# A change to a kernel

A Trainium2 kernel in Tile. Each change is traced through the code before it is run; then its result is given, and at the end why.

## The inputs

From the reference program:

~~~python
D_MODEL = 1024
BATCH = 1
SEQ = 2048
DEPTH = 1
CHUNK = 64
Q_BLOCK = 128
HEAD_DIM = 64
N_DIFF_HEADS = 4
DIFF_V_DIM = 2 * HEAD_DIM
N_SB_HEADS = 8
DIFF_WIDTH = N_DIFF_HEADS * DIFF_V_DIM
SB_WIDTH = N_SB_HEADS * HEAD_DIM
MIX_WIDTH = DIFF_WIDTH + SB_WIDTH
DIFF_QK_WIDTH = N_DIFF_HEADS * 2 * HEAD_DIM
IN_SPLITS = (DIFF_QK_WIDTH, 2 * DIFF_QK_WIDTH, 2 * DIFF_QK_WIDTH + DIFF_WIDTH,
             2 * DIFF_QK_WIDTH + DIFF_WIDTH + SB_WIDTH,
             2 * DIFF_QK_WIDTH + DIFF_WIDTH + 2 * SB_WIDTH)
IN_WIDTH = 2 * DIFF_QK_WIDTH + DIFF_WIDTH + 3 * SB_WIDTH
D_FF = 4 * D_MODEL
EPS = 1e-6
NEG_INF = -1e30
kernel_name = "hymba_diffattn_stickbreak_sqrelu_block"
_first_inputs = setup_inputs
_narrow_inputs = setup_inputs
_drawn_inputs = setup_inputs
def setup_inputs(seed: int = 0) -> dict:
    key = jax.random.key(seed)
    ks = jax.random.split(key, 16)
    f32 = jnp.float32
    def nrm(k, shape, scale):
        return jax.random.normal(k, shape, f32) * scale
    return {
        "x": nrm(ks[0], (BATCH, SEQ, D_MODEL), 1.0),
        "norm1_g": 1.0 + nrm(ks[1], (DEPTH, D_MODEL), 0.02),
        "w_in": nrm(ks[2], (DEPTH, D_MODEL, IN_WIDTH), D_MODEL ** -0.5),
        "lambda_q1": nrm(ks[3], (DEPTH, HEAD_DIM), 0.1),
        "lambda_k1": nrm(ks[4], (DEPTH, HEAD_DIM), 0.1),
        "lambda_q2": nrm(ks[5], (DEPTH, HEAD_DIM), 0.1),
        "lambda_k2": nrm(ks[6], (DEPTH, HEAD_DIM), 0.1),
        "diff_subln_g": 1.0 + nrm(ks[7], (DEPTH, DIFF_V_DIM), 0.02),
        "sb_norm_g": 1.0 + nrm(ks[8], (DEPTH, HEAD_DIM), 0.02),
        "w_out": nrm(ks[9], (DEPTH, MIX_WIDTH, D_MODEL), MIX_WIDTH ** -0.5),
        "norm2_g": 1.0 + nrm(ks[10], (DEPTH, D_MODEL), 0.02),
        "w_up": nrm(ks[11], (DEPTH, D_MODEL, D_FF), D_MODEL ** -0.5),
        "w_down": nrm(ks[12], (DEPTH, D_FF, D_MODEL), D_FF ** -0.5),
        "final_norm_g": 1.0 + nrm(ks[13], (D_MODEL,), 0.02),
    }
def setup_inputs(seed=0):
    import zlib
    import numpy as np
    out = dict(_first_inputs(seed))
    spreads = {}
    factors = {'lambda_q1': 4.432,
     'lambda_k1': 3.215,
     'lambda_q2': 8.0,
     'diff_subln_g': 5.95,
     'sb_norm_g': 5.28,
     'norm2_g': 3.766,
     'final_norm_g': 2.733}
    for name, (base, spread) in spreads.items():
        noise = np.random.default_rng([zlib.crc32(name.encode()), seed]).standard_normal(out[name].shape)
        drawn = base * np.exp(spread * noise) if base else spread * noise
        out[name] = __import__('jax').numpy.asarray(drawn.astype(out[name].dtype))
    for name, factor in factors.items():
        out[name] = (out[name] * factor).astype(out[name].dtype)
    return out
def setup_inputs(seed=0):
    out = dict(_narrow_inputs(seed))
    wider = {'lambda_q2': 12.0, 'diff_subln_g': 4.01, 'sb_norm_g': 4.01, 'final_norm_g': 3.07}
    for name, times in wider.items():
        mean = out[name].mean()
        out[name] = (mean + times * (out[name] - mean)).astype(out[name].dtype)
    return out
def setup_inputs(seed=0):
    import zlib
    import numpy as np
    out = dict(_drawn_inputs(seed))
    spreads = {}
    factors = {'lambda_q2': 8.0}
    for name, (base, spread) in spreads.items():
        noise = np.random.default_rng([zlib.crc32(name.encode()), seed]).standard_normal(out[name].shape)
        drawn = base * np.exp(spread * noise) if base else spread * noise
        out[name] = __import__('jax').numpy.asarray(drawn.astype(out[name].dtype))
    for name, factor in factors.items():
        out[name] = (out[name] * factor).astype(out[name].dtype)
    return out
~~~

## The kernel

This version passes the check below. Parts that the changes do not touch are left out, as marked.

~~~python
import math
from contextlib import ExitStack
import concourse.bass as bass
import concourse.tile as tile
from concourse import mybir
from concourse._compat import with_exitstack
from concourse.masks import make_identity
F32 = mybir.dt.float32
F32R = mybir.dt.float32r
BF16 = mybir.dt.bfloat16
AF = mybir.ActivationFunctionType
ALU = mybir.AluOpType
PSUM = bass.MemoryType.PSUM
DRAM = bass.MemoryType.DRAM
P = 128
S = 2048
D = 1024
DB = D // P
DFF = 4096
TW = 512
NT = S // TW
NG = 8
NDIFF = 4
NHEADS = 12
EPS = 1e-6
LAMBDA_INIT = 0.8 - 0.6 * math.exp(-0.0)
BIG = 1.0e30
FW = 2
HW = 1024
TLS = False
WLOOK = 2
SLOOK = 2
WRB = 3
WPB = 2
XSG = 5
VD = 4
VDEF = 4
BAL = 1
CW = 1024
RW = "tile"
LAG = 3
ATB = 4
KB = 4
VB = 5
PSS = 2
PST = 3
PSO = 1
PSP = 2
ROWB = 6
TMPB = 5
LA_D = 1
LA_S = 3
MARG = 0.3
DEL_D = 0.6
DEL_S = 0.1
ALR = 0
MSD = 24
def f32(ap):
    return ap.bitcast(F32)
@with_exitstack
def hybrid_block(ctx, tc, xT, n1g, w_in, lq1, lk1, lq2, lk2, subg, sbg, w_out, n2g, w_up, w_down, fg, outT):
    nc = tc.nc
    PE, V, A, G = nc.tensor, nc.vector, nc.scalar, nc.gpsimd
    const = ctx.enter_context(tc.tile_pool(name="const", bufs=1))
    dram = ctx.enter_context(tc.tile_pool(name="dram", bufs=1, space=DRAM))
    small = ctx.enter_context(tc.tile_pool(name="small", bufs=6))
    ident = const.tile([P, P], F32, name="ident")
    make_identity(nc, ident)
    identb = const.tile([P, P], BF16, name="identb")
    ones = const.tile([P, P], F32, name="ones")
    G.memset(ones, 1.0)
    sel = const.tile([P, 4], F32, name="sel")
    G.memset(sel, 0.0)
# ... lines 74 to 76 left out
    selr = const.tile([P, 4], F32R, name="selr")
    V.tensor_copy(selr, sel)
    def load_vec(src, name, shape):
        t = const.tile(shape, F32, name=name)
        nc.sync.dma_start(t, src)
        return t
    g1t = load_vec(n1g, "g1t", [P, DB])
    g2t = const.tile([P, DB], F32, name="g2t")
    gft = const.tile([P, DB], F32, name="gft")
    gain_d = const.tile([P, 1], F32, name="gain_d")
    gain_s = const.tile([P, 1], F32, name="gain_s")
    neg_lam = const.tile([P, 1], F32, name="neg_lam")
    def late_consts():
# ... lines 90 to 92 left out
        V.tensor_scalar(out=gain_d, in0=gain_d, scalar1=1.0 - LAMBDA_INIT, scalar2=None, op0=ALU.mult)
        nc.sync.dma_start(gain_s[0:64], sbg)
        nc.sync.dma_start(gain_s[64:128], sbg)
        le = const.tile([P, 2], F32, name="le")
        for n, (qv, kv_) in enumerate(((lq1, lk1), (lq2, lk2))):
            qt = small.tile([P, 64], F32, name="lqt", bufs=1)
            kt = small.tile([P, 64], F32, name="lkt", bufs=1)
# ... lines 100 to 103 left out
        A.activation(out=le, in_=le, func=AF.Exp)
        V.tensor_tensor(out=neg_lam, in0=le[:, 1:2], in1=le[:, 0:1], op=ALU.subtract)
        V.tensor_scalar(out=neg_lam, in0=neg_lam, scalar1=-LAMBDA_INIT, scalar2=None, op0=ALU.add)
    k_scr = [[dram.tile([P, 1024], F32, name=f"ks{t}_{g}") for g in range(NG)] for t in range(NT - 1)]
    v_scr = [[dram.tile([P, 1024], F32, name=f"vs{t}_{g}") for g in range(NG)] for t in range(NT - 1)]
    o_scr = [[dram.tile([P, TW], F32, name=f"os{t}_{g}") for g in range(NG)] for t in range(NT)]
    ms_scr = [dram.tile([NHEADS, TW], F32, name=f"ms{t}") for t in range(NT)]
    l_scr = [[dram.tile([TW], F32, name=f"ls{t}_{g}") for g in range(NDIFF)] for t in range(NT)]
    r_scr = [dram.tile([NHEADS, TW], F32, name=f"rs{t}") for t in range(NT)]
    h_scr = [[dram.tile([P, TW], F32, name=f"hs{t}_{d}") for d in range(DB)] for t in range(NT)]
    wrp = ctx.enter_context(tc.tile_pool(name="wrp", bufs=WRB))
    wp = ctx.enter_context(tc.tile_pool(name="wp", bufs=WPB))
    xp = ctx.enter_context(tc.tile_pool(name="xp", bufs=1))
    bcp = ctx.enter_context(tc.tile_pool(name="bcp", bufs=1))
    tpa = ctx.enter_context(tc.tile_pool(name="tpa", bufs=TMPB))
    ps_p = ctx.enter_context(tc.tile_pool(name="ps_p", bufs=PSP, space=PSUM))
    sqs0 = bcp.tile([P, TW], F32, name="sqs0")
    rb2 = []
    def rsqrt(v, n, p=P):
        s = small.tile([P, 64], F32, name="rs_s", bufs=1)[:p, :n]
        r = small.tile([P, 64], F32, name="rs_r", bufs=1)[:p, :n]
        t = small.tile([P, 64], F32, name="rs_t", bufs=1)[:p, :n]
        A.activation(out=s, in_=v, func=AF.Sqrt)
        V.reciprocal(out=r, in_=s)
        V.tensor_tensor(out=t, in0=r, in1=r, op=ALU.mult)
        V.tensor_tensor(out=t, in0=t, in1=v, op=ALU.mult)
        V.tensor_scalar(out=t, in0=t, scalar1=-0.5, scalar2=1.5, op0=ALU.mult, op1=ALU.add)
        V.tensor_tensor(out=r, in0=r, in1=t, op=ALU.mult)
        return r
    def rstd_rows(sq, out, dg, pool=None, tag="pp"):
        nb = TW // P
        pool = pool or ps_p
        ps = pool.tile([P, TW], F32, tag=tag, name="ps_sum")
        for b in range(nb):
            PE.matmul(ps[:, b:b + 1], lhsT=sq[:, b * P:(b + 1) * P], rhs=ones[:, 0:1], start=True, stop=True)
        v = small.tile([P, nb], F32, name="rs_v")
        V.tensor_scalar(out=v, in0=ps[:, 0:nb], scalar1=1.0 / D, scalar2=EPS, op0=ALU.mult, op1=ALU.add)
        r = rsqrt(v, nb)
        for b in range(nb):
            V.tensor_scalar(out=dg[:, b * P:(b + 1) * P], in0=ident, scalar1=r[:, b:b + 1], scalar2=None, op0=ALU.mult)
        yield
        ps2 = pool.tile([P, TW], F32, tag=tag, name="ps_bc")
        PE.matmul(ps2, lhsT=ones, rhs=dg, start=True, stop=True)
        A.copy(out, ps2)
    light = [A]
    def copy(out, in_):
        if light[0] is A:
            A.copy(out, in_)
        else:
            V.tensor_copy(out, in_)
    def subtract(out, in0, in1):
        (G if light[0] is A else V).tensor_tensor(out=out, in0=in0, in1=in1, op=ALU.subtract)
    def load_w(src, pool, tag, parts=1):
        wr = wrp.tile([P, D], F32, tag="wr", name="wr")
        if len(src.shape) == 3:
            src = src.rearrange("p a c -> p (a c)")
        n = D // parts
        for c in range(0, D, n):
            nc.sync.dma_start(wr[:, c:c + n], src[:, c:c + n])
        return wr, pool, tag, n
    def split_w(wr, pool, tag, n):
        wh = pool.tile([P, D], F32R, tag=tag + "h", name=tag + "h")
        wl = pool.tile([P, D], F32R, tag=tag + "l", name=tag + "l")
        for c in range(0, D, n):
            copy(wh[:, c:c + n], wr[:, c:c + n])
            G.tensor_tensor(out=wl[:, c:c + n], in0=wr[:, c:c + n], in1=f32(wh[:, c:c + n]), op=ALU.subtract)
        return wh, wl
    def cols(g):
        return (4 + g, g, 8 + g) if g < NDIFF else (12 + g, 8 + g, 16 + g)
    w_srcs = [w_in[c] for _ in range(NT) for g in range(NG) for c in cols(g)]
    w_srcs += [w_out[d] for _ in range(NT) for d in range(DB)]
    w_srcs += [w_up[f] for _ in range(S // HW) for f in range(DFF // P)]
    w_got, w_raw = [], []
    w_next = [0]
    def next_w():
        while len(w_raw) < WLOOK and w_next[0] < len(w_srcs):
            w_raw.append(load_w(w_srcs[w_next[0]], wp, "w"))
            w_next[0] += 1
        while len(w_got) < SLOOK and w_raw:
            w_got.append(split_w(*w_raw.pop(0)))
        return w_got.pop(0)
    def mm3(ps, w, cs, xh, xl, start, stop):
        wh, wl = w
        PE.matmul(ps, lhsT=wh[:, cs], rhs=xh, start=start, stop=False)
        PE.matmul(ps, lhsT=wh[:, cs], rhs=xl, start=False, stop=False)
        PE.matmul(ps, lhsT=wl[:, cs], rhs=xh, start=False, stop=stop)
    def blk(d):
        return slice(d * P, (d + 1) * P)
    later = []
    def defer(fn, steps):
        later.append([steps, fn])
    def tick():
        for it in list(later):
            it[0] -= 1
            if it[0] <= 0:
                later.remove(it)
                it[1]()
    def flush():
        while later:
            later.pop(0)[1]()
    def run_later(gen, steps):
        def go():
            if next(gen, 0) != 0:
                defer(go, steps)
        defer(go, steps)
    def out_proj(T, mixed, sqs):
        for g in range(NG):
            rb = tpa.tile([P, TW], F32, tag="tmp", name="rb")
            if g < NDIFF:
                nc.sync.dma_start(rb, r_scr[T][g:g + 1, :].to_broadcast([P, TW]))
            else:
                h0 = 4 + 2 * (g - 4)
                nc.sync.dma_start(rb[0:64], r_scr[T][h0:h0 + 1, :].to_broadcast([64, TW]))
                nc.sync.dma_start(rb[64:128], r_scr[T][h0 + 1:h0 + 2, :].to_broadcast([64, TW]))
            ot = tpa.tile([P, TW], F32, tag="tmp", name="om")
            nc.sync.dma_start(ot, o_scr[T][g])
            gain = gain_d if g < NDIFF else gain_s
            V.scalar_tensor_tensor(out=ot, in0=ot, scalar=gain[:, 0:1], in1=rb, op0=ALU.mult, op1=ALU.mult)
            mh, ml = mixed(g)
            A.copy(mh, ot)
            V.tensor_tensor(out=ml, in0=ot, in1=f32(mh), op=ALU.subtract)
            if g == 0:
                ms = []
            ms.append((mh, ml))
            yield
        for d in range(DB):
            w = next_w()
            xr = tpa.tile([P, TW], F32, tag="tmp", name="xr")
            nc.sync.dma_start(xr, xT[blk(d), T * TW:(T + 1) * TW])
            ps = ps_p.tile([P, TW], F32, tag="pp", name="ps_h")
            for g in range(NG):
                mm3(ps, w, blk(g), ms[g][0], ms[g][1], g == 0, g == NG - 1)
                yield
            V.tensor_tensor(out=xr, in0=ps, in1=xr, op=ALU.add)
            nc.sync.dma_start(h_scr[T][d], xr)
            if d == 0:
                A.activation(out=sqs, in_=xr, func=AF.Square)
            else:
                sq = tpa.tile([P, TW], F32, tag="tmp", name="sq")
                A.activation(out=sq, in_=xr, func=AF.Square)
                V.tensor_tensor(out=sqs, in0=sqs, in1=sq, op=ALU.add)
        yield
        if T > 0:
            run_later(rstd_rows(sqs, rb2[T], tpa.tile([P, TW], F32, tag="tmp", name="dg")), 3)
    def head_stats(T):
        v = small.tile([96, 64], F32, name="msv", bufs=1)
        l = small.tile([96, 64], F32, name="msl", bufs=1)
        G.memset(l, 1.0)
        nc.sync.dma_start(v, ms_scr[T].rearrange("h (b t) -> (h b) t", t=64))
        for g in range(NDIFF):
            nc.sync.dma_start(l[8 * g:8 * g + 8], l_scr[T][g].rearrange("(b t) -> b t", t=64))
        V.tensor_tensor(out=l, in0=l, in1=l, op=ALU.mult)
        V.scalar_tensor_tensor(out=v, in0=l, scalar=EPS, in1=v, op0=ALU.mult, op1=ALU.add)
        r = rsqrt(v, 64, 96)
        nc.sync.dma_start(r_scr[T].rearrange("h (b t) -> (h b) t", t=64), r)
    def xtiles(n):
        return (xp.tile([P, TW], F32R, tag=f"xh{n}", name=f"xh{n}"),
                xp.tile([P, TW], F32R, tag=f"xl{n}", name=f"xl{n}"))
    with ExitStack() as pa:
        acon = pa.enter_context(tc.tile_pool(name="acon", bufs=1))
        qp = pa.enter_context(tc.tile_pool(name="qp", bufs=2))
        kp = pa.enter_context(tc.tile_pool(name="kp", bufs=KB))
        vp = pa.enter_context(tc.tile_pool(name="vp", bufs=VB))
        rowp = pa.enter_context(tc.tile_pool(name="rowp", bufs=ROWB))
        atp = pa.enter_context(tc.tile_pool(name="atp", bufs=ATB))
        ap_ = pa.enter_context(tc.tile_pool(name="ap", bufs=2))
        ps_s = pa.enter_context(tc.tile_pool(name="ps_s", bufs=PSS, space=PSUM))
        ps_t = pa.enter_context(tc.tile_pool(name="ps_t", bufs=PST, space=PSUM))
        ps_o = pa.enter_context(tc.tile_pool(name="ps_o", bufs=PSO, space=PSUM))
        base = acon.tile([P, S], F32, name="base")
        maskb = acon.tile([P, P], BF16, name="maskb")
        G.iota(base, pattern=[[-1, S]], base=S - P, channel_multiplier=1, allow_small_or_imprecise_dtypes=True)
        def attention_consts():
            V.tensor_copy(identb, ident)
            A.activation(out=base, in_=base, func=AF.Abs)
            G.memset(base[0:64, S - 64:S], BIG)
            G.memset(maskb, 0.0)
            G.affine_select(out=maskb, in_=maskb, compare_op=ALU.is_gt, fill=-BIG, base=0, pattern=[[-1, P]],
                            channel_multiplier=1)
        rbx, xs = {}, {}
        q2t, qlt, kt, vt = {}, {}, {}, {}
        def x_stats(T, tiles=None):
            rbx[T] = ap_.tile([P, TW], F32, tag="rbx", name="rbx")
            sqs = sqs0
            for d in range(DB):
                if tiles is None:
                    raw = tpa.tile([P, TW], F32, tag="tmp", name="xraw")
                    nc.sync.dma_start(raw, xT[blk(d), T * TW:(T + 1) * TW])
                else:
                    raw = tiles[d]
                sq = sqs if d == 0 else tpa.tile([P, TW], F32, tag="tmp", name="sq")
                if tiles is not None and d % 2 == 0:
                    G.tensor_tensor(out=sq, in0=raw, in1=raw, op=ALU.mult)
                else:
                    A.activation(out=sq, in_=raw, func=AF.Square)
                if d > 0:
                    V.tensor_tensor(out=sqs, in0=sqs, in1=sq, op=ALU.add)
                yield
            yield from rstd_rows(sqs, rbx[T], tpa.tile([P, TW], F32, tag="tmp", name="dg"), ps_t, "pt")
        first_stats = []
        v_left = {}
        def load_x(T):
            raws = {}
            rows = [rowp.tile([P, 2064], F32, tag="row", name="xrow") for _ in range(2)] if T == 0 else None
            stats = x_stats(0, raws) if T == 0 else None
            for d in range(DB):
                if T == 0:
                    raw = raws[d] = rows[d // 4][:, (d % 4) * TW:(d % 4 + 1) * TW]
                else:
                    raw = tpa.tile([P, TW], F32, tag="tmp", name="xraw")
                nc.sync.dma_start(raw, xT[blk(d), T * TW:(T + 1) * TW])
                h, lo = xs[d] = xtiles(d)
                A.activation(out=h, in_=raw, func=AF.Copy, scale=g1t[:, d:d + 1])
                V.scalar_tensor_tensor(out=lo, in0=raw, scalar=g1t[:, d:d + 1], in1=f32(h), op0=ALU.mult, op1=ALU.subtract)
                if T == 0:
                    next(stats)
            if T == 0:
                first_stats.append(stats)
        def project(T, g):
            diff = g < NDIFF
# ... lines 324 to 330 left out
            kk = kp.tile([P, 1024], F32R, tag="k", name="k")
            vv = vp.tile([P, 1024], F32R, tag="v", name="v")
            kt[T, g, T], vt[T, g, T] = kk, vv
            for t in (range(T) if diff else range(T - 1, -1, -1)):
                for tt, pool, scr, nm in ((kt, kp, k_scr, "k"), (vt, vp, v_scr, "v")):
                    k2 = pool.tile([P, 1024], F32R, tag=nm, name=nm)
                    nc.sync.dma_start(f32(k2), scr[t][g])
                    tt[T, g, t] = k2
            q2 = qp.tile([P, 2, TW], F32R, tag="q2", name="q2")
            ql = qp.tile([P, TW], F32R, tag="ql", name="ql")
# ... lines 341 to 359 left out
            for n in range(3):
# ... lines 361 to 364 left out
                ps = ps_p.tile([P, TW], F32, tag="pp", name="ps_proj")
# ... lines 366 to 385 left out
        def values_of(T, g):
            fn = v_left.pop((T, g), None)
            if fn is not None:
                fn()
        def scaled(T, ps, by):
            tmp = tpa.tile([P, TW], F32, tag="tmp", name="pj")
            if by == 1.0:
                V.tensor_tensor(out=tmp, in0=ps, in1=rbx[T], op=ALU.mult)
            else:
                V.scalar_tensor_tensor(out=tmp, in0=ps, scalar=by, in1=rbx[T], op0=ALU.mult, op1=ALU.mult)
            return tmp
        def transpose_v(T, g, vv, vf):
            pt = ps_t.tile([P, TW], F32, tag="pt", name="ps_vt")
# ... lines 399 to 412 left out
        def scores(T, g, m, qb, c, n, diag):
            kv = kt[T, g, c]
            q2, ql = q2t[T, g], qlt[T, g]
            ps = ps_s.tile([P, TW], F32, tag="ps", name="ps_sc")
            r = slice(64 * m, 64 * m + 64)
            PE.matmul(ps[:, :n], lhsT=q2[:, m, blk(qb)], rhs=kv[:, m * TW:m * TW + n], start=True, stop=False)
            PE.matmul(ps[:, :n], lhsT=ql[r, blk(qb)], rhs=kv[r, m * TW:m * TW + n], start=False, stop=not diag)
            if diag:
                PE.matmul(ps[:, n - P:n], lhsT=identb, rhs=maskb, start=False, stop=True)
            return ps
        todo = []
        def weigh(T, g, po, kbs, getter, diff, m, last_kb, first, last, done):
            values_of(T, g)
            for n0 in range(0, len(kbs), 2):
                part = kbs[n0:n0 + 2]
                pt = ps_t.tile([P, TW], F32, tag="pt", name="ps_at")
# ... lines 429 to 435 left out
                ah = atp.tile([P, TW], F32R, tag="ah", name="ah")
                al = atp.tile([P, TW], F32R, tag="al", name="al")
# ... lines 438 to 467 left out
        def finish(T, g, j, ot):
            tok = j * 256
            nc.sync.dma_start(o_scr[T][g][:, tok:tok + 256], ot)
            sq = ap_.tile([P, 256], F32, tag="osq", name="osq", bufs=1)
            sh = ap_.tile([P, 256], F32R, tag="osh", name="osh", bufs=1)
            sl = ap_.tile([P, 256], F32R, tag="osl", name="osl", bufs=1)
# ... lines 474 to 477 left out
            def sums():
                ps = ps_p.tile([P, TW], F32, tag="pp", name="ps_ms")
                PE.matmul(ps[0:2, 0:256], lhsT=s2, rhs=sh, start=True, stop=False)
                PE.matmul(ps[0:2, 0:256], lhsT=s2, rhs=sl, start=False, stop=True)
                ms = ap_.tile([P, 256], F32, tag="osq", name="ms", bufs=1)
                V.tensor_copy(ms[0:nh], ps[0:nh, 0:256])
                nc.sync.dma_start(ms_scr[T][h0:h0 + nh, tok:tok + 256], ms[0:nh])
                if g == NG - 1 and j == 1:
                    head_stats(T)
            defer(sums, MSD)
        def next_po():
            return ps_o.tile([P, 2 * P], F32, tag="po", name="po")
        def diff_stages(T, g):
            slope = 2.0 ** (-2 * (g + 1))
            lsum = []
            def stage(j):
                atts = []
                def scores_of():
                    if j == 0:
                        lsum.append(small.tile([P, TW // P], F32, tag="lsum", name="lsum", bufs=2))
                    for qq in range(2):
# ... lines 499 to 501 left out
                        mn = small.tile([P, 2, NT], F32, tag="mn", name="mn")
                        l = small.tile([P, 1], F32, tag="l", name="l")
                        rows = []
                        order = [T] + list(range(T))
                        for m in range(2):
                            row = rowp.tile([P, 2064], F32, tag="row", name="row")
# ... lines 508 to 519 left out
                        r = small.tile([P, 1], F32, tag="r", name="r")
                        V.reciprocal(out=r, in_=l)
                        c2 = small.tile([P, 1], F32, tag="c2", name="c2")
# ... lines 523 to 531 left out
                def weigh_of():
                    last_kb = 4 * T + 2 * j + 1
                    mine = {}
                    def done():
                        ot = ap_.tile([P, 2 * P], F32, tag="ot", name="ot")
                        A.copy(ot, mine["po"])
                        finish(T, g, j, ot)
                    yield from weigh(T, g, mine, list(range(last_kb + 1)), lambda qq, kb: atts[qq][:, blk(kb)],
                                     True, 0, last_kb, True, True, done)
# ... lines 541 to 543 left out
        def sb_stages(T, g):
            out = []
            state = {}
            def stage(j, m, c):
                last_kb = 4 * T + 2 * j + 1
                mine = {}
                def scores_of():
                    row = rowp.tile([P, 2064], F32, tag="row", name="row")
# ... lines 552 to 571 left out
                def weigh_of():
                    tv = mine["tv"]
                    hi_kb = last_kb if c == T else 4 * c + 3
                    def done():
                        if c > 0:
                            return
                        if m == 0:
                            state["ot"] = ap_.tile([P, 2 * P], F32, tag="ot", name="ot")
                        po, ot = state[j, m, "po"]["po"], state["ot"]
                        tmp = ap_.tile([P, 2 * P], F32, tag="osq", name="otmp", bufs=1)
# ... lines 582 to 591 left out
        units = [(T, g) for T in range(NT) for g in range(NG)]
        stages = []
        for u, (T, g) in enumerate(units):
# ... lines 595 to 617 left out
        cum = [0.0]
        for x in steps:
            cum.append(cum[-1] + x[2])
        fills = [project(T, g) for T, g in units]
        fills.append(out_proj(0, xtiles, sqs0))
        start = [cum[first_S[u]] for u in range(len(units))] + [cum[-1]]
        for _ in fills[0]:
            pass
        fu = 1
        done_f = 0.0
        gens = {}
        NF = 27.0
        for e, (k, is_s, _) in enumerate(steps):
            u = stages[k][0]
            if is_s and first_S[u] == e:
                while fu <= u:
                    for _ in fills[fu]:
                        tick()
                    fu += 1
                    done_f = 0.0
            light[0] = A if stages[k][1] or not BAL else V
            if (k, is_s) not in gens:
                gens[k, is_s] = stages[k][2 if is_s else 3]()
            next(gens[k, is_s], 0)
            tick()
            if fu < len(fills):
                a0, a1 = start[fu - 1], start[fu] * (1 - MARG) + start[fu - 1] * MARG
                want = NF * (cum[e + 1] - a0) / max(1e-6, a1 - a0)
                while fu < len(fills) and done_f < want:
                    if next(fills[fu], 0) == 0:
                        fu += 1
                        done_f = 0.0
                        break
                    tick()
                    done_f += 1.0
            last_of = e + 1 == len(steps) or not any(x[0] == k and x[1] == is_s for x in steps[e + 1:e + 60])
            if last_of:
                for _ in gens[k, is_s]:
                    tick()
        light[0] = A
        while todo:
            todo.pop(0)()
        flush()
        for f in fills[fu:]:
            for _ in f:
                tick()
        flush()
    with ExitStack() as pb:
        hp = pb.enter_context(tc.tile_pool(name="hp", bufs=1, reuse_waits=RW))
        rb2 += [hp.tile([P, TW], F32, name=f"rb2_{t}") for t in range(NT)]
        NH = S // HW
        NTH = HW // TW
        NCH = DFF // (FW * P)
        ps_d = pb.enter_context(tc.tile_pool(name="ps_d", bufs=4, space=PSUM))
        def hp_tiles(n):
            return (hp.tile([P, TW], F32R, tag=f"hh{n}", name=f"hh{n}"),
                    hp.tile([P, TW], F32R, tag=f"hl{n}", name=f"hl{n}"))
        def prep(H, t, out):
            for d in range(DB):
                raw = tpa.tile([P, TW], F32, tag="tmp", name="hraw")
                nc.sync.dma_start(raw, h_scr[H * NTH + t][d])
                h, lo = (hp_tiles if t == 0 else xtiles)(d)
                A.activation(out=h, in_=raw, func=AF.Copy, scale=g2t[:, d:d + 1])
                V.scalar_tensor_tensor(out=lo, in0=raw, scalar=g2t[:, d:d + 1], in1=f32(h), op0=ALU.mult, op1=ALU.subtract)
                out[t, d] = h, lo
                yield
        hs = {}
        with ExitStack() as pm:
            mp = pm.enter_context(tc.tile_pool(name="mp", bufs=1, reuse_waits=RW))
            def mtiles(g):
                return (mp.tile([P, TW], F32R, tag=f"mh{g}", name="mh"),
                        mp.tile([P, TW], F32R, tag=f"ml{g}", name="ml"))
            run_later(rstd_rows(sqs0, rb2[0], tpa.tile([P, TW], F32, tag="tmp", name="dg")), 3)
            gens = [out_proj(T, mtiles if T % 2 else xtiles, mp.tile([P, TW], F32, tag="sqs", name="sqs", bufs=2)) for T in range(1, NT)]
            for _ in range(NG):
                next(gens[0])
            for n, gen in enumerate(gens):
                if n + 1 < len(gens):
                    for k, _ in enumerate(gen):
                        tick()
                        if k >= 12 and k % 6 == 0 and k < 12 + 6 * NG:
                            next(gens[n + 1])
                else:
                    side = prep(0, 0, hs)
                    for _ in gen:
                        tick()
                        next(side, 0)
                    for _ in side:
                        pass
            flush()
        bp = pb.enter_context(tc.tile_pool(name="bp", bufs=2, reuse_waits=RW))
        accs = {}
        def load_acc(H):
            for t in range(NTH):
                for d in range(DB):
                    a = hp.tile([P, TW], F32, tag=f"acc{t}_{d}", name="acc")
                    nc.sync.dma_start(a, h_scr[H * NTH + t][d])
                    accs[H, t, d] = a
        def final(H, t):
            T = H * NTH + t
            sqs = bp.tile([P, TW], F32, tag="fs", name="sqs")
            for d in range(DB):
                a = accs[H, t, d]
                if d == 0:
                    A.activation(out=sqs, in_=a, func=AF.Square)
                else:
                    sq = tpa.tile([P, TW], F32, tag="tmp", name="sq")
                    A.activation(out=sq, in_=a, func=AF.Square)
                    V.tensor_tensor(out=sqs, in0=sqs, in1=sq, op=ALU.add)
                yield
            rb3 = bp.tile([P, TW], F32, tag="rb3", name="rb3", bufs=1)
            yield
            yield from rstd_rows(sqs, rb3, tpa.tile([P, TW], F32, tag="tmp", name="dg"))
            for d in range(DB):
                a = accs[H, t, d]
                V.scalar_tensor_tensor(out=a, in0=a, scalar=gft[:, d:d + 1], in1=rb3, op0=ALU.mult, op1=ALU.mult)
                nc.sync.dma_start(outT[blk(d), T * TW:(T + 1) * TW], a)
                yield
        def chain(*gens):
            for g in gens:
                yield from g
        def down_w(c):
            return [split_w(*load_w(w_down[blk(c * FW + f), :], bp, "d")) for f in range(FW)]
        def up(H, us):
            for f in range(FW):
                w = next_w()
                for t in range(NTH):
                    ps = ps_p.tile([P, TW], F32, tag="pp", name="ps_u")
                    for d in range(DB):
                        mm3(ps, w, blk(d), hs[t, d][0], hs[t, d][1], d == 0, d == DB - 1)
                    u = tpa.tile([P, TW], F32, tag="tmp", name="u")
                    V.scalar_tensor_tensor(out=u, in0=ps, scalar=0.0, in1=rb2[H * NTH + t], op0=ALU.max, op1=ALU.mult)
                    G.tensor_tensor(out=u, in0=u, in1=u, op=ALU.mult)
                    uh = bp.tile([P, TW], F32R, tag="uh", name="uh", bufs=6)
                    ul = bp.tile([P, TW], F32R, tag="ul", name="ul", bufs=6)
                    A.copy(uh, u)
                    V.tensor_tensor(out=ul, in0=u, in1=f32(uh), op=ALU.subtract)
                    us[t, f] = (uh, ul)
                    yield
        def down(H, ws, us):
            for t in range(NTH):
                for d in range(DB):
                    ps = ps_d.tile([P, TW], F32, tag="pd", name="ps_d")
                    for f in range(FW):
                        mm3(ps, ws[f], blk(d), us[t, f][0], us[t, f][1], f == 0, f == FW - 1)
                    a = accs[H, t, d]
                    V.tensor_tensor(out=a, in0=ps, in1=a, op=ALU.add)
                    yield
        side = chain(prep(0, 1, hs))
        for _ in side:
            pass
        for H in range(NH):
            for c in range(NCH):
                us = {}
                wd = down_w(c)
                if c == 0:
                    load_acc(H)
                for _ in up(H, us):
                    for _ in range(10 if c == 0 else 2):
                        next(side, 0)
                    tick()
                if c + 1 == NCH and H + 1 < NH:
                    for _ in side:
                        pass
                    side = chain(prep(H + 1, 0, hs), prep(H + 1, 1, hs))
                if c + 1 < NCH:
                    for _ in down(H, wd, us):
                        next(side, 0)
                        tick()
                else:
                    fin = [final(H, t) for t in range(NTH)]
                    for n, _ in enumerate(down(H, wd, us)):
                        next(side, 0)
                        next(fin[n // DB])
                        if n >= DB:
                            next(fin[0], 0)
                        tick()
                    for _ in side:
                        pass
                    side = chain(*fin)
        for _ in side:
            pass
        flush()
def kernel(x, norm1_g, w_in, lambda_q1, lambda_k1, lambda_q2, lambda_k2, diff_subln_g, sb_norm_g, w_out,
           norm2_g, w_up, w_down, final_norm_g):
    import numpy as np
    import concourse.bacc as bacc
    from concourse.bass_utils import run_bass_kernel_spmd
    def c(a):
        return np.ascontiguousarray(a)
    def blocks(w):
        return c(w.reshape(DB, P, -1, P).transpose(2, 1, 0, 3))
    ins = {
        "xT": c(np.asarray(x)[0].T),
        "n1g": c(np.asarray(norm1_g).reshape(DB, P).T),
        "w_in": blocks(np.asarray(w_in)[0]),
        "lq1": c(np.asarray(lambda_q1).reshape(1, 64)),
        "lk1": c(np.asarray(lambda_k1).reshape(1, 64)),
        "lq2": c(np.asarray(lambda_q2).reshape(1, 64)),
        "lk2": c(np.asarray(lambda_k2).reshape(1, 64)),
        "subg": c(np.asarray(diff_subln_g).reshape(P, 1)),
        "sbg": c(np.asarray(sb_norm_g).reshape(64, 1)),
        "w_out": blocks(np.asarray(w_out)[0]),
        "n2g": c(np.asarray(norm2_g).reshape(DB, P).T),
        "w_up": blocks(np.asarray(w_up)[0]),
        "w_down": c(np.asarray(w_down)[0]),
        "fg": c(np.asarray(final_norm_g).reshape(DB, P).T),
    }
    nc = bacc.Bacc("TRN2", target_bir_lowering=False, num_devices=1)
    args = [nc.dram_tensor(f"in_{n}", a.shape, mybir.dt.from_np(a.dtype), kind="ExternalInput").ap() for n, a in ins.items()]
    args.append(nc.dram_tensor("outT", (D, S), F32, kind="ExternalOutput").ap())
    with tile.TileContext(nc, schedule_with_timeline_sim=TLS) as tc:
        hybrid_block(tc, *args)
    r = run_bass_kernel_spmd(nc, [{f"in_{n}": a for n, a in ins.items()}], core_ids=[0])
    return c(r.results[0]["outT"].T)[None]
~~~

## The check

Each version is built for the chip and then run in the instruction-level simulator with its race detector on. The run must end, and the outputs must be finite and agree with the reference within bounds. A version can fail by a data race, a semaphore race, a deadlock, NaN or inf, wrong values, a read of memory that it has not written, or a refusal by the build. The simulator fills memory that was never written with NaN and refuses most reads of bytes that still belong to an earlier tile. Tile gives a tile its slot at its first write; tiles of one tag take their slots in the order in which the code first writes them, while other ready work may be reordered; a deadlock over slots is found when the kernel is built.

## Change 1, to the kernel above

~~~diff
--- before.py
+++ after.py
@@ -55,6 +55,16 @@
 DEL_S = 0.1
 ALR = 0
 MSD = 24
+STD = 12
+MXS = 5
+MX0 = 6
+TDR = 5
+TDF = 12
+NFO = 10.0
+FW1 = 14
+TSP = 2
+P1S = 4
+PPU = 2
 def f32(ap):
     return ap.bitcast(F32)
 @with_exitstack
@@ -130,8 +140,8 @@
         V.tensor_scalar(out=t, in0=t, scalar1=-0.5, scalar2=1.5, op0=ALU.mult, op1=ALU.add)
         V.tensor_tensor(out=r, in0=r, in1=t, op=ALU.mult)
         return r
-    def rstd_rows(sq, out, dg, pool=None, tag="pp"):
-        nb = TW // P
+    def rstd_rows(sq, out, pool=None, tag="pp"):
+        nb = out.shape[-1] // P
         pool = pool or ps_p
         ps = pool.tile([P, TW], F32, tag=tag, name="ps_sum")
         for b in range(nb):
@@ -139,12 +149,14 @@
         v = small.tile([P, nb], F32, name="rs_v")
         V.tensor_scalar(out=v, in0=ps[:, 0:nb], scalar1=1.0 / D, scalar2=EPS, op0=ALU.mult, op1=ALU.add)
         r = rsqrt(v, nb)
+        dg = tpa.tile([P, TW], F32, tag="tmp", name="dg")
         for b in range(nb):
             V.tensor_scalar(out=dg[:, b * P:(b + 1) * P], in0=ident, scalar1=r[:, b:b + 1], scalar2=None, op0=ALU.mult)
         yield
         ps2 = pool.tile([P, TW], F32, tag=tag, name="ps_bc")
-        PE.matmul(ps2, lhsT=ones, rhs=dg, start=True, stop=True)
-        A.copy(out, ps2)
+        n = nb * P
+        PE.matmul(ps2[:, :n], lhsT=ones, rhs=dg[:, :n], start=True, stop=True)
+        A.copy(out, ps2[:, :n])
     light = [A]
     def copy(out, in_):
         if light[0] is A:
@@ -175,12 +187,14 @@
     w_srcs += [w_up[f] for _ in range(S // HW) for f in range(DFF // P)]
     w_got, w_raw = [], []
     w_next = [0]
-    def next_w():
+    def fill_w():
         while len(w_raw) < WLOOK and w_next[0] < len(w_srcs):
             w_raw.append(load_w(w_srcs[w_next[0]], wp, "w"))
             w_next[0] += 1
         while len(w_got) < SLOOK and w_raw:
             w_got.append(split_w(*w_raw.pop(0)))
+    def next_w():
+        fill_w()
         return w_got.pop(0)
     def mm3(ps, w, cs, xh, xl, start, stop):
         wh, wl = w
@@ -242,9 +256,7 @@
                 sq = tpa.tile([P, TW], F32, tag="tmp", name="sq")
                 A.activation(out=sq, in_=xr, func=AF.Square)
                 V.tensor_tensor(out=sqs, in0=sqs, in1=sq, op=ALU.add)
-        yield
-        if T > 0:
-            run_later(rstd_rows(sqs, rb2[T], tpa.tile([P, TW], F32, tag="tmp", name="dg")), 3)
+        run_later(rstd_rows(sqs, rb2[T]), STD)
     def head_stats(T):
         v = small.tile([96, 64], F32, name="msv", bufs=1)
         l = small.tile([96, 64], F32, name="msl", bufs=1)
@@ -299,7 +311,7 @@
                 if d > 0:
                     V.tensor_tensor(out=sqs, in0=sqs, in1=sq, op=ALU.add)
                 yield
-            yield from rstd_rows(sqs, rbx[T], tpa.tile([P, TW], F32, tag="tmp", name="dg"), ps_t, "pt")
+            yield from rstd_rows(sqs, rbx[T], ps_t, "pt")
         first_stats = []
         v_left = {}
         def load_x(T):
@@ -642,7 +654,7 @@
             tick()
             if fu < len(fills):
                 a0, a1 = start[fu - 1], start[fu] * (1 - MARG) + start[fu - 1] * MARG
-                want = NF * (cum[e + 1] - a0) / max(1e-6, a1 - a0)
+                want = (NF if fu < len(units) else NFO) * (cum[e + 1] - a0) / max(1e-6, a1 - a0)
                 while fu < len(fills) and done_f < want:
                     if next(fills[fu], 0) == 0:
                         fu += 1
@@ -655,12 +667,15 @@
                 for _ in gens[k, is_s]:
                     tick()
         light[0] = A
+        rest = fills[fu]
         while todo:
             todo.pop(0)()
-        flush()
-        for f in fills[fu:]:
-            for _ in f:
+            for _ in range(TDR):
+                next(rest)
                 tick()
+        for _ in range(TDF):
+            next(rest)
+            tick()
         flush()
     with ExitStack() as pb:
         hp = pb.enter_context(tc.tile_pool(name="hp", bufs=1, reuse_waits=RW))
@@ -687,115 +702,133 @@
             def mtiles(g):
                 return (mp.tile([P, TW], F32R, tag=f"mh{g}", name="mh"),
                         mp.tile([P, TW], F32R, tag=f"ml{g}", name="ml"))
-            run_later(rstd_rows(sqs0, rb2[0], tpa.tile([P, TW], F32, tag="tmp", name="dg")), 3)
-            gens = [out_proj(T, mtiles if T % 2 else xtiles, mp.tile([P, TW], F32, tag="sqs", name="sqs", bufs=2)) for T in range(1, NT)]
-            for _ in range(NG):
-                next(gens[0])
+            gens = [rest] + [out_proj(T, mtiles if T % 2 else xtiles, mp.tile([P, TW], F32, tag="sqs", name="sqs", bufs=2)) for T in range(1, NT)]
+            sides = gens[1:] + [prep(0, 0, hs)]
             for n, gen in enumerate(gens):
-                if n + 1 < len(gens):
-                    for k, _ in enumerate(gen):
-                        tick()
-                        if k >= 12 and k % 6 == 0 and k < 12 + 6 * NG:
-                            next(gens[n + 1])
-                else:
-                    side = prep(0, 0, hs)
-                    for _ in gen:
-                        tick()
-                        next(side, 0)
-                    for _ in side:
-                        pass
-            flush()
+                mixed = 0
+                for k, _ in enumerate(gen):
+                    tick()
+                    if k >= (MX0 if n else 0) and k % (MXS if n else 3) == 0 and mixed < NG:
+                        next(sides[n])
+                        mixed += 1
+                while mixed < NG:
+                    next(sides[n])
+                    mixed += 1
         bp = pb.enter_context(tc.tile_pool(name="bp", bufs=2, reuse_waits=RW))
         accs = {}
-        def load_acc(H):
-            for t in range(NTH):
-                for d in range(DB):
-                    a = hp.tile([P, TW], F32, tag=f"acc{t}_{d}", name="acc")
-                    nc.sync.dma_start(a, h_scr[H * NTH + t][d])
-                    accs[H, t, d] = a
-        def final(H, t):
+        def load_acc(H, t, d):
+            accs[H, t, d] = hp.tile([P, TW], F32, tag=f"acc{t}_{d}", name="acc")
+            nc.sync.dma_start(accs[H, t, d], h_scr[H * NTH + t][d])
+        def final(H, t, c0=0, n=TW, wait=3):
             T = H * NTH + t
+            cs = slice(c0, c0 + n)
+            last = H + 1 == NH and t + 1 == NTH
             sqs = bp.tile([P, TW], F32, tag="fs", name="sqs")
             for d in range(DB):
-                a = accs[H, t, d]
+                a = accs[H, t, d][:, cs]
                 if d == 0:
-                    A.activation(out=sqs, in_=a, func=AF.Square)
+                    A.activation(out=sqs[:, :n], in_=a, func=AF.Square)
                 else:
                     sq = tpa.tile([P, TW], F32, tag="tmp", name="sq")
-                    A.activation(out=sq, in_=a, func=AF.Square)
-                    V.tensor_tensor(out=sqs, in0=sqs, in1=sq, op=ALU.add)
+                    A.activation(out=sq[:, :n], in_=a, func=AF.Square)
+                    (V if H + 1 == NH else G).tensor_tensor(out=sqs[:, :n], in0=sqs[:, :n], in1=sq[:, :n], op=ALU.add)
                 yield
             rb3 = bp.tile([P, TW], F32, tag="rb3", name="rb3", bufs=1)
-            yield
-            yield from rstd_rows(sqs, rb3, tpa.tile([P, TW], F32, tag="tmp", name="dg"))
+            for _ in range(wait):
+                yield
+            for _ in rstd_rows(sqs, rb3[:, :n]):
+                for _ in range(3):
+                    yield
             for d in range(DB):
-                a = accs[H, t, d]
-                V.scalar_tensor_tensor(out=a, in0=a, scalar=gft[:, d:d + 1], in1=rb3, op0=ALU.mult, op1=ALU.mult)
-                nc.sync.dma_start(outT[blk(d), T * TW:(T + 1) * TW], a)
+                a = accs[H, t, d][:, cs]
+                end = last and c0 + n == TW
+                eng = G if H + 1 == NH and (not end or d % 2) else V
+                eng.scalar_tensor_tensor(out=a, in0=a, scalar=gft[:, d:d + 1], in1=rb3[:, :n], op0=ALU.mult, op1=ALU.mult)
+                (nc.scalar if end and d % 2 else nc.sync).dma_start(outT[blk(d), T * TW + c0:T * TW + c0 + n], a)
+                if H + 1 < NH:
+                    load_acc(H + 1, t, d)
                 yield
         def chain(*gens):
             for g in gens:
                 yield from g
         def down_w(c):
             return [split_w(*load_w(w_down[blk(c * FW + f), :], bp, "d")) for f in range(FW)]
-        def up(H, us):
-            for f in range(FW):
-                w = next_w()
-                for t in range(NTH):
-                    ps = ps_p.tile([P, TW], F32, tag="pp", name="ps_u")
+        def up(H, us, by_tile):
+            if by_tile:
+                w0 = next_w()
+                ws = [w0, w_got.pop(0)]
+                order = [(f, t) for t in range(NTH) for f in range(FW)]
+            else:
+                ws = []
+                order = [(f, t) for f in range(FW) for t in range(NTH)]
+            for f, t in order:
+                if f == len(ws):
+                    ws.append(next_w())
+                w = ws[f]
+                ps = ps_p.tile([P, TW], F32, tag="pp", name="ps_u")
+                for d in range(DB):
+                    mm3(ps, w, blk(d), hs[t, d][0], hs[t, d][1], d == 0, d == DB - 1)
+                    yield
+                u = tpa.tile([P, TW], F32, tag="tmp", name="u")
+                V.scalar_tensor_tensor(out=u, in0=ps, scalar=0.0, in1=rb2[H * NTH + t], op0=ALU.max, op1=ALU.mult)
+                G.tensor_tensor(out=u, in0=u, in1=u, op=ALU.mult)
+                uh = bp.tile([P, TW], F32R, tag="uh", name="uh", bufs=6)
+                ul = bp.tile([P, TW], F32R, tag="ul", name="ul", bufs=6)
+                A.copy(uh, u)
+                V.tensor_tensor(out=ul, in0=u, in1=f32(uh), op=ALU.subtract)
+                us[t, f] = (uh, ul)
+            fill_w()
+        def down(H, ws, us, parts=(1,) * NTH):
+            for t in range(NTH):
+                n = TW // parts[t]
+                for cs in (slice(c, c + n) for c in range(0, TW, n)):
                     for d in range(DB):
-                        mm3(ps, w, blk(d), hs[t, d][0], hs[t, d][1], d == 0, d == DB - 1)
-                    u = tpa.tile([P, TW], F32, tag="tmp", name="u")
-                    V.scalar_tensor_tensor(out=u, in0=ps, scalar=0.0, in1=rb2[H * NTH + t], op0=ALU.max, op1=ALU.mult)
-                    G.tensor_tensor(out=u, in0=u, in1=u, op=ALU.mult)
-                    uh = bp.tile([P, TW], F32R, tag="uh", name="uh", bufs=6)
-                    ul = bp.tile([P, TW], F32R, tag="ul", name="ul", bufs=6)
-                    A.copy(uh, u)
-                    V.tensor_tensor(out=ul, in0=u, in1=f32(uh), op=ALU.subtract)
-                    us[t, f] = (uh, ul)
-                    yield
-        def down(H, ws, us):
-            for t in range(NTH):
-                for d in range(DB):
-                    ps = ps_d.tile([P, TW], F32, tag="pd", name="ps_d")
-                    for f in range(FW):
-                        mm3(ps, ws[f], blk(d), us[t, f][0], us[t, f][1], f == 0, f == FW - 1)
-                    a = accs[H, t, d]
-                    V.tensor_tensor(out=a, in0=ps, in1=a, op=ALU.add)
-                    yield
-        side = chain(prep(0, 1, hs))
-        for _ in side:
-            pass
+                        ps = ps_d.tile([P, TW], F32, tag="pd", name="ps_d")
+                        for f in range(FW):
+                            mm3(ps[:, cs], ws[f], blk(d), us[t, f][0][:, cs], us[t, f][1][:, cs], f == 0, f == FW - 1)
+                        a = accs[H, t, d][:, cs]
+                        V.tensor_tensor(out=a, in0=ps[:, cs], in1=a, op=ALU.add)
+                        yield
+        side = prep(0, 1, hs)
+        fins = iter(())
+        for t in range(NTH):
+            for d in range(DB):
+                load_acc(0, t, d)
         for H in range(NH):
             for c in range(NCH):
                 us = {}
                 wd = down_w(c)
-                if c == 0:
-                    load_acc(H)
-                for _ in up(H, us):
-                    for _ in range(10 if c == 0 else 2):
-                        next(side, 0)
+                end = c + 1 == NCH
+                for n, _ in enumerate(up(H, us, c == 0 or end)):
+                    if end and n == 16 and H + 1 < NH:
+                        side = prep(H + 1, 0, hs)
+                    if next(side, 0) == 0:
+                        next(fins, 0)
                     tick()
-                if c + 1 == NCH and H + 1 < NH:
-                    for _ in side:
-                        pass
-                    side = chain(prep(H + 1, 0, hs), prep(H + 1, 1, hs))
-                if c + 1 < NCH:
+                for _ in side:
+                    pass
+                if not end:
                     for _ in down(H, wd, us):
-                        next(side, 0)
+                        next(fins, 0)
                         tick()
                 else:
-                    fin = [final(H, t) for t in range(NTH)]
-                    for n, _ in enumerate(down(H, wd, us)):
-                        next(side, 0)
+                    if H + 1 < NH:
+                        side = prep(H + 1, 1, hs)
+                        parts = (1,) * NTH
+                        fin = [final(H, t, wait=FW1 if t else 3) for t in range(NTH)]
+                    else:
+                        parts = (1,) * (NTH - 1) + (TSP,)
+                        fin = [final(H, t) for t in range(NTH - 1)]
+                        fin += [final(H, NTH - 1, q * TW // TSP, TW // TSP) for q in range(TSP)]
+                    for n, _ in enumerate(down(H, wd, us, parts)):
+                        if n >= P1S:
+                            next(side, 0)
+                        for f in fin[:n // DB]:
+                            next(f, 0)
                         next(fin[n // DB])
-                        if n >= DB:
-                            next(fin[0], 0)
                         tick()
-                    for _ in side:
-                        pass
-                    side = chain(*fin)
-        for _ in side:
+                    fins = chain(*fin)
+        for _ in fins:
             pass
         flush()
 def kernel(x, norm1_g, w_in, lambda_q1, lambda_k1, lambda_q2, lambda_k2, diff_subln_g, sb_norm_g, w_out,
~~~

### Trace

1. The hunks in order.
- Constants `STD` to `PPU`; `PPU` is never read.
- `rstd_rows`: `nb` comes from `out`; `dg` (tag `tmp`) is allocated inside; the broadcast uses `ps2[:, :n]`.
- `fill_w` is split from `next_w` (tags `wr`, `wh`, `wl`).
- `out_proj`: the last `yield` goes; `rb2[T]` statistics are deferred by 12 ticks for every T.
- `x_stats`: call signature only.
- `NFO` paces the last fill; `rest` is advanced 5 steps per `todo` item, then 12, then moves into `gens`.
- `gens`/`sides` pacing; `flush()` removed.
- `load_acc` per block, called from `final`.
- `final`: column slices, Pool adds, Pool `scalar_tensor_tensor`, stores from the ACT queue.
- `up`: `by_tile` order, a yield per `d`. `down`: `parts`, `ps[:, cs]`.
- Main loop: `side`, `fins`, `fin`.

2. `rstd_rows`. For `rb3[:, :256]`, `nb` = 2: `ps[:, 0:2]`, `dg[:, :256]` and `sqs[:, :256]` are all written before being read. Each matmul has `start=True` and stays within 512 columns. `dg` is live across the `yield`. In `run_later` the first piece returns `None`, `None != 0`, so the matmul is deferred another 12 ticks. Do later `tmp` tiles (5 slots) close a cycle? In `out_proj` 12 ticks are 1.5 `d` trips (`xr`, `sq`: about 3 tiles) plus side steps (`rb`, `ot`, about 2 steps: 4 tiles). More than 5 allocations can fall in the window, but slots come from a free pool and `dg` holds only one. The others release independently of the broadcast matmul.

3. `rest`. `out_proj` yields 8 + 64 = 72 times. `NFO` = 10 with `MARG` = 0.3 gives `want` up to 10/0.7, about 14.3, so about 15 steps are taken in the main loop and `fu` stays at 32. Then 5 per `todo` item plus 12 must stay within 57, which allows 9 items. `weigh`, which fills `todo`, is partly left out, so the count cannot be formed. `rb2[0]` is evaluated at the end of `rest`, inside `pb`, after `rb2 +=`.

4. Does `out_proj(0)` overwrite tags `xh{n}` under a reader? It starts only once fill 31, the last projection, is exhausted. `values_of` and `v_left` are left out in part. `r_scr[0]` is written by `head_stats(0)`, 24 ticks after T = 0 finishes. `r_scr[3]` is written at the kept `flush()` that ends `pa`.

5. Mixing in `pb`. For n = 0, `k % 3 == 0` fires at 0, 3, ..., 21, and the `while` tops up to 8. For n ≥ 1 it fires at k = 10, 15, ..., 45, exactly 8 steps of the 64 left. T = 1 and 3 use `mtiles`, T = 2 uses `xtiles` while T = 1 runs, after `rest` has finished with them. `prep(0, 0)` runs beside T = 3 into `hh`/`hl` and reads `h_scr[0]`, long written. `sqs` has 2 buffers: T = 3 first writes it at its k = 8, after T = 1's tile was read 12 ticks into T = 2.

6. Removed `flush()`. T = 3's statistics are still pending when `pm` closes, and `sqs` belongs to `mp`. The read is traced at tick 12 of the first `up`, the broadcast at tick 24. Meanwhile `bp` opens and may take `mp`'s bytes. Is the read ordered before those bytes are reused? The release of a tile depends on all its accessors, and both pools carry `reuse_waits=RW`. Whether a tile may be accessed after its pool closed is not settled by printed lines, and the Trainium skill does not say. The question stays open. `rb2[3]` is first read at H = 1; `rb2[0]` and `rb2[1]` were written during T = 1 and T = 2.

7. Weights, `wh`/`wl` with 2 slots. With `by_tile`, `next_w()` leaves one entry in `w_got`, and `w_got.pop(0)` takes it without a new split, so the first weight's slot is held for 24 steps and the second's for 32. `fill_w()` afterwards splits two more, whose writes follow the readers. At H = 1, c = 15 the previous `fill_w` left sources 62 and 63 in `w_got`, so both pops succeed. `wr` has 3 slots, `w_raw` holds at most 2, and `down_w` cycles the third.

8. `prep` across halves. At c = 15, H = 0 the order is (0,0), (1,0), (0,1), (1,1). The yield n = 15 follows the last read of `hs[0, 7]`, so `prep(1, 0)` at n = 16 replaces entries no longer read; only `hs[1, d]` is used from there. `prep(1, 1)` starts at `down` step 4, after `up` ended: steps 4 to 15 give 12 calls for 8 blocks. At H = 0, c = 0 `prep(0, 1)` takes n = 0 to 7, and t = 1 begins at n = 16.

9. `load_acc(1, t, d)` must be traced before `down(1, c=0)` looks it up. `final(0, 0)`: 8 square steps at n = 0 to 7, then 3 waits, 3 yields, 8 stores: 22 steps, 16 taken in `down`, 6 left. `final(0, 1)`: 8 + 14 + 3 + 8 = 33 steps, 8 taken, 25 left. Total 31; `chain` adds no step at the hand-over. `up` yields 32 times with `side` exhausted, so 32 calls cover 31. Each load follows the store of the same single-slot tag.

10. Last half. `down` yields 8 + 8 + 8 = 24 times; `fin[n // 8]` squares block `d` right after its add, on columns 0:512, 0:256, 256:512. `ps[:, cs]` starts with `start=True` in its own bank tile. `fs` has 2 buffers: `fin[0]`'s `sqs` is read at its step 12 (n = 11), and `fin[2]` first writes at n = 16. `rb3` has 1 buffer: `fin[0]` writes it at step 15 (n = 14) and reads through step 22 (n = 21); `fin[1]` writes at its step 15, n = 22. `fin[2]` writes only after `chain` exhausts `fin[1]`. PSUM: `ps_p` 2 plus `ps_d` 4 banks.

11. Engine legality. The Pool `tensor_tensor` adds use `sqs` and `sq`, both SBUF. The ACT-queue store is a plain fp32 copy, allowed on HWDGE. The new line `eng.scalar_tensor_tensor(out=a, in0=a, scalar=gft[:, d:d + 1], in1=rb3[:, :n], ...)` runs with `eng = G` for H = 1, except at even `d` of the last column slice (`end`). Its operands are SBUF, so the PSUM ban is respected. Every other printed `scalar_tensor_tensor` is on `V`. The Trainium skill's "GPSIMD Engine Reference" names `tensor_tensor`, `memset`, `tensor_copy` and `iota` for this engine and does not say whether the fused form with a pointer scalar is accepted. This stays open.

12. Forecast. No index, slot or step count traced above breaks; the tightest is step 9, closed by 32 calls for 31 steps. Two doubts depend on builder behaviour: the Pool fused instruction (a refusal) and the read of `sqs` after `mp` closes. Neither is certain from the printed lines. The riskiest access is that `sqs` read, expected to be held by the release that waits on all accessors. A pass is the likeliest single outcome, a build refusal next.

Verdict before the run: it passes the check (chance of passing: 50 in 100).

### Result

The version was refused by the build.

~~~text
ValueError: I-27724: Engine Pool is invalid for TensorScalarPtr instruction. Must be DVE. A scalar_tensor_tensor runs only on the Vector engine (DVE), and the compiler refuses the program. Use nc.vector.scalar_tensor_tensor
  line 863, in kernel: hybrid_block(tc, *args)
  line 827, in hybrid_block: next(f, 0)
  line 746, in final: eng.scalar_tensor_tensor(out=a, in0=a, scalar=gft[:, d:d + 1], in1=rb3[:, :n], op0=ALU.mult, op1=ALU.mult)
~~~

## Trying a fix

Step 11 left this open: the message's engine Pool is `G`, and its TensorScalarPtr is the `eng.scalar_tensor_tensor` of `final`, which `eng = G` redirected from `V`. A repair that keeps VectorE relieved as intended can give Pool a legal form: ACT applies the gain, then Pool multiplies by `rb3`.

~~~diff
--- before.py
+++ after.py
@@ -743,6 +743,9 @@
                 a = accs[H, t, d][:, cs]
                 end = last and c0 + n == TW
-                eng = G if H + 1 == NH and (not end or d % 2) else V
-                eng.scalar_tensor_tensor(out=a, in0=a, scalar=gft[:, d:d + 1], in1=rb3[:, :n], op0=ALU.mult, op1=ALU.mult)
+                if H + 1 == NH and (not end or d % 2):
+                    A.activation(out=a, in_=a, func=AF.Copy, scale=gft[:, d:d + 1])
+                    G.tensor_tensor(out=a, in0=a, in1=rb3[:, :n], op=ALU.mult)
+                else:
+                    V.scalar_tensor_tensor(out=a, in0=a, scalar=gft[:, d:d + 1], in1=rb3[:, :n], op0=ALU.mult, op1=ALU.mult)
                 (nc.scalar if end and d % 2 else nc.sync).dma_start(outT[blk(d), T * TW + c0:T * TW + c0 + n], a)
                 if H + 1 < NH:
~~~

Every fused instruction now runs on `V`. The pair uses forms already printed: an ACT `Copy` with a pointer scale in `prep`, and a Pool `tensor_tensor` multiply in `up`. The product keeps its order, and no tile is added. All three operands of the Pool multiply are in SBUF. The remaining risk is a fault hidden behind the refusal, chiefly the statistics that read `sqs` after `mp` closes, or a slot deadlock among the `tmp` tiles. Chance of passing: 80 in 100.

The patched version passed the check.

The run confirms that the refusal is gone and that neither the late `sqs` read nor the `tmp` slots stopped the patched version, which was not run on a chip. The patch cures the fault for the check. It gives up the single fused instruction: in the last half, 20 of the 24 column blocks now take an ACT `Copy` and a Pool multiply. The other four stay fused on `V`, and no other printed `scalar_tensor_tensor` needs mending.

## Why change 1 failed

The rule comes from the message: a `scalar_tensor_tensor` runs only on the Vector engine, wherever its operands lie. Before the change, `final` issued it on `V` for both halves. With the change, H = 0 still chose `V`, so the first half was traced without complaint. `fin[0]` of H = 1 reached the Pool form first, at its step 15, n = 14 of the last `down`.

On a chip. The build refuses this version, so no program exists and nothing reaches a chip.

The trace in hindsight. Step 11 reached the failing line and left it undecided: "This stays open." Step 12 then ranked it below a pass: "A pass is the likeliest single outcome, a build refusal next." The step's own observation pointed the other way: "Every other printed `scalar_tensor_tensor` is on `V`". The printed `up` shows the same pattern, with the fused form on `V` and only a plain `tensor_tensor` on `G`. The line is issued at H = 1 whatever the schedule, so if Pool does not take the form, the build must refuse the version.

The second doubt, step 6's read of `sqs` after `mp` closes, was named the riskiest access. The patched version keeps those lines and passed the check, so they were not a fault there. The counts in steps 9 and 10 hold.

To carry over. When a change moves an instruction to another engine, check that this instruction form exists on that engine, not only that its operands lie in legal memory.
